# A change to a kernel

A Trainium2 kernel in raw Bass. Each change is traced through the code before it is run; then its result is given, and at the end why.

## The inputs

From the reference program:

~~~python
D_MODEL = 1024
BATCH = 1
SEQ = 256
DEPTH = 2
CHUNK = 64
Q_BLOCK = 128
HEAD_DIM = 64
MEM_LEN = 256
MEM_HEADS = 4
MEM_W = MEM_HEADS * HEAD_DIM
MIX_W = D_MODEL
BR_W = MIX_W - MEM_W
A_HEADS = BR_W // HEAD_DIM
B_HEADS = BR_W // (2 * HEAD_DIM)
LORA_W = 64
LORA_A = 64
N_A = DEPTH // 2
N_B = DEPTH - N_A
A_SHIFT = 3 * BR_W + LORA_W + LORA_A
A_IN = A_SHIFT + BR_W + 2 * MEM_W
B_IN = 2 * BR_W + 2 * MEM_W
NORM_EPS = 1e-6
LNX_EPS = 64e-5
DEPTH_2 = 1
N_META = 16
D_FF = 2816
RET_HEADS = 4
RET_DK = 256
RET_DV = 512
RET_CHUNK = 128
ATT_HEADS = 8
ATT_DH = 128
IDX_HEADS = 8
IDX_DH = 64
TOPK_MAX = 256
DSA_QBLOCK = 32
ROPE_THETA = 10000.0
EPS = 1e-6
RET_QK = RET_HEADS * RET_DK
RET_V = RET_HEADS * RET_DV
ATT_W = ATT_HEADS * ATT_DH
IDX_Q = IDX_HEADS * IDX_DH
IN_SPLITS = (RET_QK, RET_QK, RET_V, RET_V, ATT_W, ATT_W, ATT_W, IDX_Q, IDX_DH, IDX_HEADS, D_MODEL, D_MODEL)
D_IN = sum(IN_SPLITS)
_drawn_inputs = setup_inputs
def setup_inputs(seed=0):
    out = dict(first_inputs(seed))
    for name, value in second_inputs(seed + 1).items():
        if name != "x":
            out[name + "_2"] = value
    return out
def setup_inputs(seed=0):
    import zlib
    import numpy as np
    out = dict(_drawn_inputs(seed))
    spreads = {}
    factors = {'mem_norm': 7.294,
     'b_lam_q1': 2.758,
     'b_lam_k1': 4.443,
     'ffn1_norm_2': 8.0,
     'mix_norm_2': 5.692,
     'ffn2_norm_2': 21.468,
     'final_norm_2': 8.295}
    for name, (base, spread) in spreads.items():
        noise = np.random.default_rng([zlib.crc32(name.encode()), seed]).standard_normal(out[name].shape)
        drawn = base * np.exp(spread * noise) if base else spread * noise
        out[name] = __import__('jax').numpy.asarray(drawn.astype(out[name].dtype))
    for name, factor in factors.items():
        out[name] = (out[name] * factor).astype(out[name].dtype)
    return out
~~~

## The kernel

This version passes the check below. Parts that the changes do not touch are left out, as marked.

~~~python
import math
from contextlib import ExitStack
import numpy as np
import concourse.bass as bass
from concourse import mybir
P = 128
D = 1024
KT = D // P
S = 256
N_META = 16
T = S + N_META
MEM = 256
# ... lines 13 to 24 left out
FF = 2816
FT = FF // P
# ... lines 27 to 40 left out
AKT = [(16, 128), (144, 128), (0, 16)]
# ... lines 42 to 59 left out
def weight_order():
# ... lines 61 to 65 left out
    ffn = lambda n: [(f"ffn{n}_{g}", p, KT) for p in range(FT) for g in ("gate", "up")] \
# ... lines 67 to 91 left out
    at, out = 0, {}
# ... lines 93 to 110 left out
def const_tables():
# ... lines 112 to 117 left out
    key = np.arange(384)[None, :]
    key = np.where(key < 128, key, key - 128)
# ... lines 120 to 147 left out
        self.sem, self.n, self.at = sem, 0, {}
    def up(self, key):
        self.n += 1
        self.at[key] = self.n
        return self.sem, 1
    def past(self, key):
        return self.sem, self.at.get(key, 0) if Signal.counting else self.at[key]
# ... lines 155 to 157 left out
    def up(self, key):
        return self.whole.up((self.name, key))
    def past(self, key):
        return self.whole.past((self.name, key))
# ... lines 162 to 164 left out
    def wait_ge(self, sem, value):
        if self.met.get(sem, 0) < value:
            self.met[sem] = value
            self.engine.wait_ge(sem, value)
# ... lines 169 to 190 left out
STREAM = [(name, p, k0, nk) for name, p, kt in weight_order() for k0, nk in chunks_of(kt)]
# ... lines 192 to 196 left out
FFN_TOK = {1: T, 2: S}
SETS = {ACT.Exp: "natural_log_exp_and_others", ACT.Ln: "natural_log_exp_and_others",
        ACT.Sigmoid: "sigmoid_and_others", ACT.Tanh: "sigmoid_and_others"}
def build(nc, xT, memT, metaT, vecs, tab_a, tab_r, tab_b, lora, w, outT):
    with ExitStack() as ctx:
# ... lines 202 to 204 left out
        def signal(name):
            signals.append(Signal(sem(name)))
            return signals[-1]
# ... lines 208 to 210 left out
        def sb(name, shape, scope=ctx, dt=F32):
            return scope.enter_context(nc.sbuf_tensor(name, shape, dt))
        banks = [ctx.enter_context(nc.psum_tensor(f"bank{i}", [P, 512], F32)) for i in range(8)]
# ... lines 214 to 216 left out
        rstd = sb("rstd", [P, T])
# ... lines 218 to 224 left out
        first = ExitStack()
# ... lines 226 to 231 left out
        ph = ExitStack()
# ... lines 233 to 275 left out
        ph = ExitStack()
# ... lines 277 to 289 left out
        mst1 = [sb(f"mst1{i}", [P, 16], ph) for i in range(2)]
        scb = [sb(f"scb{i}", [P, 2, 384], ph) for i in range(3)]
        ptb = [sb(f"ptb1{i}", [P, 384], ph) for i in range(2)]
        stb = [sb(f"stb{i}", [P, 16], ph) for i in range(4)]
        sb("space", [P, 752], ph)
        splits += [(sb(f"wh0_{i}", [P, WC], ph, F32R), sb(f"wl0_{i}", [P, WC], ph, F32R)) for i in range(N_EXTRA1)]
        ph.close()
# ... lines 297 to 314 stand in the diff
            ph.close()
        iq = sb("iq", [P, 4, S])
        ikm = sb("ikm", [P, 2, T])
        iw = sb("iw", [P, 2, IDX_HEADS])
        score = sb("score", [P, QW])
        mask = sb("mask", [P, QW])
        top8 = sb("top8", [P, 8])
# ... lines 322 to 348 left out
        x2 = lambda k, n_tok: res[:, k, T - n_tok:T]
# ... lines 350 to 392 left out
        w_hi, w_lo, used = signal("weights_hi"), signal("weights_lo"), signal("weights_used")
# ... lines 394 to 402 left out
        inv_e, ed_e = signal("decay_inv"), signal("decay_exp")
        k_sq = signal("key_sq")
        k_norm, bt, ah = steps_of("keys_by_vector", "norm", "b_tilde", "a_hat")
        k_f = signal("key_factor")
# ... lines 407 to 413 left out
        vt_mm, vt_d, bk_mm, bk_d = (signal(n) for n in ("v_turn", "v_tok", "bk_turn", "bk_tok"))
        bon_mm, bon = signal("bonus_mm"), signal("bonus")
        mat_mm, mat_d, wmm, wd, umm, ud, ymm, yd, st_mm, st_d = (signal(n) for n in (
            "mat_mm", "mat", "w_mm", "w", "u_mm", "u", "y_mm", "y", "state_mm", "state"))
        ws_mm, wsd = signal("w_of_state_mm"), signal("w_of_state")
# ... lines 419 to 421 left out
        qm_d, sg, gated = signal("q_mem"), signal("sigmoid"), signal("silu")
        gn_d, gn_sq = signal("gn_centred"), signal("gn_sq")
        gn_g, gn_w, gn = steps_of("gn_by_vector", "gain", "scaled", "y")
        branch = signal("branch_gated")
        mo_sq, mo_y, mo_s, mo_x = (signal(n) for n in ("mix_sq", "mix_y", "mix_scaled", "mix_x"))
        ev1, sil1 = signal("proj1"), signal("silu1")
        lam_a, lam_mm, lam_e, lam_d, lam, sub_d = (signal(n) for n in (
            "lam_mul", "lam_mm", "lam_exp", "lam_diff", "lam", "subln"))
        d_b, d_max, d_neg, d_rec, d_lam, d_mul, d_p, d_r = steps_of(
# ... lines 431 to 436 stand in the diff
            "rope_tables", "rope_cos", "rope_sin", "rope", "idx_k_copied", "idx_k"))
        iw_t, iw_mm, iw_d, sc_mm, sc_r, sc_d = (signal(n) for n in (
            "idx_w_scaled", "idx_w_turn", "idx_w", "score_mm", "score_relu", "score"))
        tk_m, tk_r, mk_a, mk_b, mk = steps_of("topk", "max", "out", "gt", "add", "mask")
        rr_v, rr = signal("ret_rope_mul"), signal("ret_rope")
        rt_s, rt_p, rt_o, rt_sq, rt_sum, rt_c, rt_y = (signal(n) for n in (
            "ret_s", "ret_p", "ret_o", "ret_sq", "ret_sq_sum", "ret_copied", "ret_y"))
        rg_a, rg_s, rg_m, rg_x = (signal(n) for n in ("rg_in", "rg_sig", "rg_mul", "rg_out"))
        g2_m, g2 = signal("gate2_in"), signal("gate2")
        mg_r, mg_a, mg = signal("merge_ret"), signal("merge_att"), signal("merged")
# ... lines 447 to 449 left out
        padded = signal("zero_rows")
        fin, fin_c = signal("final"), signal("final_scaled")
        fin_p = signal("final_by_pool")
        SRC = {
# ... lines 454 to 461 left out
            "hid1": (lambda k: hid[1][0][:, k, :], lambda k: hid[1][1][:, k, :], f_lo, 1),
            "mix": (lambda k: hi_of[T][:, k, :], lambda k: lo_of[T][:, k, :], in_lo, "mix"),
            "mixq": (lambda k: hi_of[T][:, k, QS], lambda k: lo_of[T][:, k, QS], in_lo, "mix"),
            "yg": (lambda k: yh[:, k, :], lambda k: yl[:, k, :], in_lo, "yg"),
            "ya": (lambda k: hi_of[S][:, k, :], lambda k: lo_of[S][:, k, :], in_lo, "ya"),
            "mg": (lambda k: yh[:, k, :], lambda k: yl[:, k, :], in_lo, "mg"),
# ... lines 468 to 473 stand in the diff
            bank = Ring(8)
            tmp = Ring(4)
            split_ring = Ring(N_SPLIT)
            extra, depth = [], [N_SPLIT]
            n_load, n_hi, ready, n_used = [0], [], [], [0]
            last_chunk = {}
# ... lines 480 to 489 left out
            def split_lo():
                n = len(ready)
                if n < len(STREAM):
                    do("w_lo", n, n_hi[n])
                    ready.append(n_hi[n])
                    load_next()
            def weights(name, panel, k0):
                n = n_used[0]
                assert STREAM[n][0:3] == (name, panel, k0), (STREAM[n], name, panel, k0)
                n_used[0] += 1
                lag = 1 if depth[0] > N_SPLIT else 0
                while len(ready) < min(n + depth[0] - lag, len(STREAM)):
                    while len(n_hi) < min(len(ready) + 1 + lag, n + depth[0], len(STREAM)) and split_ring.free:
# ... lines 503 to 580 left out
            def fill(n=1):
                for _ in range(n):
                    if between:
# ... lines 584 to 588 left out
                        src, n_tok, evac = jobs[name](panel)
# ... lines 590 to 624 left out
            def memory_heads(layer, j):
                ps, pts, sts_ = mem_rings[layer]
# ... lines 627 to 1020 left out
            def ffn(n):
# ... lines 1022 to 1029 left out
                def up_evac(panel, b, m):
                    u, f_u_ = tmp.take()
# ... lines 1032 to 1299 left out
        MO = {0: (ybuf0, ysq0, N_META, "pre1"), 1: (ybuf1, ysq1, 0, "ffn1")}
# ... lines 1301 to 1304 left out
        def after(on, events):
            for s, key in events:
                on.wait_ge(*s.past(key))
        def sync_program(sp):
            on = Lane(sp)
            for kind, *a in steps:
                if kind == "load":
                    n, = a
                    name, p, k0, nk = STREAM[n]
                    if n >= N_RAW:
                        on.wait_ge(*w_hi.past(n - N_RAW))
                        on.wait_ge(*w_lo.past(n - N_RAW))
                    sp.dma_start(raws[n % N_RAW][:, 0:nk * P], w[name][p][:, k0 * P:(k0 + nk) * P]).then_inc(
# ... lines 1318 to 1335 left out
        def gpsimd_program(g):
            on = Lane(g)
            for kind, *a in steps:
# ... lines 1339 to 1344 left out
                elif kind == "square_sum":
                    tag, k = a
                    total, ready = square(tag, 0)
                    if k == 1:
                        on.wait_ge(*ready)
                    else:
                        on.wait_ge(*sq_sum.past((tag, k - 1)))
                    tile, ready = square(tag, k)
                    on.wait_ge(*ready)
                    g.tensor_tensor(total, total, tile, ALU.add).then_inc(*sq_sum.up((tag, k)))
                elif kind == "final":
# ... lines 1356 to 1358 left out
                    g.tensor_tensor(x, x, rstd[:, 0:S].unsqueeze(1).broadcast_to([P, 2, S]), ALU.mult).then_inc(
# ... lines 1360 to 1388 left out
                elif kind == "silu" and a[0] == "gate":
                    i = a[1]
                    on.wait_ge(*gated.past(("gate", i)))
                    on.wait_ge(*bon.past(i))
                    g.tensor_scalar(zk[:, i, :], zk[:, i, :], col("lnb", i), None, ALU.add).then_inc(*bon_l.up(i))
# ... lines 1394 to 1403 left out
                elif kind == "ffn_up":
                    n, panel, b, m, t, s, u, f_u_ = a
# ... lines 1406 to 1408 left out
                elif kind == "phase" and a[0] in ("ffn1", "ffn2", "mix", "ret"):
                    on.wait_ge(*used.past(a[1]))
# ... lines 1411 to 1418 left out
                elif kind == "rope":
# ... lines 1420 to 1422 left out
                    g.tensor_tensor(ROPE[fam][2](panel), tmp2[t][:, 0:n_tok], tmp2[s][:, 0:n_tok], ALU.add).then_inc(
                        *rp.up((fam, panel)))
                elif kind == "ret_sum":
# ... lines 1426 to 1431 left out
                    g.tensor_tensor(tmp2[t0][:, 0:S], tmp2[t0][:, 0:S], tmp2[t][:, 0:S], ALU.add).then_inc(
                        *rt_sum.up((h, e)))
                elif kind == "ret_rope":
                    which, h, b1, m1, b, m, t, f_t = a
                    dst, n_tok = (rq, S) if which == "q" else (rk, T)
                    part = [tmp2[i][:, 0:n_tok] for i in t]
                    on.wait_ge(*rr_v.past((which, h, 1)))
                    g.tensor_tensor(dst[:, 2 * h, :], part[0], part[1], ALU.subtract)
                    on.wait_ge(*rr_v.past((which, h)))
                    g.tensor_tensor(dst[:, 2 * h + 1, :], part[2], part[3], ALU.add).then_inc(
                        *rr.up((which, h)))
        def scalar_program(s):
            on = Lane(s)
            loaded = [None]
            def tables(func):
# ... lines 1447 to 1452 stand in the diff
                on.wait_ge(*rs_sum.past(tag))
                s.activation(out, x, ACT.Ln, bias=add).then_inc(*rs_ln.up(tag))
                on.wait_ge(*rs_ln.past(tag))
                s.activation(out, out, ACT.Exp, scale=-0.5).then_inc(*rs.up(tag))
            def sigmoid(out, x, key):
                tables(ACT.Sigmoid)
                s.activation(out, x, ACT.Sigmoid).then_inc(*sg.up(key))
            s.dma_start(cols[:, :], vecs).then_inc(in_cols, 16)
            for kind, *a in steps:
                if kind == "w_hi":
                    n, buf, freed = a
                    nk = STREAM[n][3]
                    on.wait_ge(in_raw[n % N_RAW], 16 * (n // N_RAW + 1))
                    after(on, freed)
                    s.activation(splits[buf][0][:, 0:nk * P], raws[n % N_RAW][:, 0:nk * P], ACT.Copy).then_inc(
                        *w_hi.up(n))
                elif kind == "mem_split":
# ... lines 1470 to 1474 left out
                    for k in range(KT):
                        s.activation((mh1 if layer else mh)[:, k, :], (mem_in1 if layer else mem_in)[:, k, :], ACT.Copy,
# ... lines 1477 to 1485 left out
                elif kind == "x_split":
                    for k in range(KT):
                        on.wait_ge(*xr.past(k // 2))
                        s.activation(xh[:, k, :], sq_x[:, k, :], ACT.Copy, scale=col("pre0", k)).then_inc(
# ... lines 1490 to 1502 left out
                elif kind == "shift":
                    panel, b, n = a
                    on.wait_ge(*used.past(n))
                    on.wait_ge(*kept_d.past(0))
                    s.activation(zdst(panel), banks[b][:, 0:S], ACT.Copy, scale=keep_mu[:, panel:panel + 1]).then_inc(
# ... lines 1508 to 1551 left out
                elif kind == "silu":
                    which, i, b, n, t, freed = a
                    on.wait_ge(*used.past(n))
                    after(on, freed)
                    sigmoid(tmp1[t][:, :], banks[b][:, 0:S], ("0" + which, i))
                elif kind == "qm":
                    j, b, n = a
                    on.wait_ge(*used.past(n))
                    s.activation(qm0[:, j, :], banks[b][:, 0:S], ACT.Copy).then_inc(*qm_d.up(j))
# ... lines 1561 to 1581 left out
                elif kind == "ed_end":
                    for i in range(BT):
                        on.wait_ge(*ed_e.past(i))
                    s.activation(ed_end[:, :], ed[:, :, 0, CH:CH + 1], ACT.Copy, scale=math.exp(-MID)).then_inc(
# ... lines 1586 to 1598 left out
                elif kind == "v_tok":
                    c, part, b, freed = a
                    on.wait_ge(*vt_mm.past((c, part)))
                    on.wait_ge(*used.past(STREAM.index(("w_mem0", 3, 0, KT))))
                    s.activation(vtok[:, c, part * 384:(part + 1) * 384], banks[b][:, 0:384], ACT.Copy).then_inc(
                        *vt_d.up((c, part)))
                elif kind == "bk_tok":
                    which, part, b, freed = a
                    on.wait_ge(*bk_mm.past((which, part)))
                    s.activation((btok, ktok)[which][:, part * 384:(part + 1) * 384], banks[b][:, 0:384],
                                 ACT.Copy).then_inc(*bk_d.up((which, part)))
                elif kind == "w":
# ... lines 1611 to 1614 left out
                    s.activation(wu_w[:, p, :], banks[b][:, 0:BT * HD], ACT.Copy).then_inc(*wd.up((c, p)))
                elif kind == "u":
                    c, p, b, freed = a
                    on.wait_ge(*umm.past((c, p)))
                    s.activation(wu_u[:, p, :], banks[b][:, 0:BT * HD], ACT.Copy, scale=-1.0).then_inc(
                        *ud.up((c, p)))
                elif kind == "y":
                    c, i, b, freed = a
                    on.wait_ge(*ymm.past((c, i)))
                    s.activation(ysb[:, i, c * CH:(c + 1) * CH], banks[b][:, 0:CH], ACT.Copy).then_inc(
# ... lines 1625 to 1641 left out
                elif kind == "mem_b":
# ... lines 1643 to 1645 left out
                    s.activation(MEMQ[layer][3][pt][:, :, :], banks[b][:, :].rearrange("p (k q) -> p k q", k=2),
                                 ACT.Copy).then_inc(*mpt.up((layer, h)))
# ... lines 1648 to 1655 left out
                elif kind == "branch0":
                    j, = a
                    on.wait_ge(*used.past(LAST_H0))
# ... lines 1659 to 1661 left out
                elif kind == "branch":
                    i, = a
                    on.wait_ge(*used.past(LAST_PRE1))
# ... lines 1665 to 1667 left out
                elif kind == "mo_evac":
                    layer, panel, b, n = a
                    on.wait_ge(*used.past(n))
# ... lines 1671 to 1677 left out
                elif kind == "mo_split":
                    layer, k = a
                    lo, tag = MO[layer][2:4]
# ... lines 1681 to 1683 left out
                    for i in (k, k + 1):
                        s.activation((x1_hi if layer else xh)[:, i, :], res[:, i, lo:T], ACT.Copy, scale=col(tag, i)).then_inc(
                            *in_hi.up((tag, i)))
                elif kind == "mo_sq":
                    layer, = a
                    lo, tag = MO[layer][2:4]
                    for k in range(KT):
                        s.activation(sqr[:, k, 0:T - lo], res[:, k, lo:T], ACT.Square).then_inc(*sq_a.up((tag, k)))
# ... lines 1692 to 1695 left out
                elif kind == "phase":
                    on.wait_ge(*used.past(a[1]))
                elif kind == "kv_split":
                    for k in range(KT):
                        on.wait_ge(*in_lo.past(("pre1", k)))
                        s.activation(kh[:, k, :], x1(k), ACT.Copy, scale=col("kvn", k)).then_inc(
# ... lines 1702 to 1707 left out
                elif kind == "dif_p":
# ... lines 1709 to 1711 left out
                    for c in range(2):
                        for t, (lo, hi) in enumerate(((0, P), (P, 384))):
                            n = 2 * c + t
                            last = s.activation(scb[pb][:, c, lo:hi], scb[pb][:, c, lo:hi], ACT.Exp,
                                                bias=stb[st][:, 4 + n:5 + n], accum_out=stb[st][:, 8 + n:9 + n])
                    last.then_inc(*d_exp.up(h))
                elif kind == "dif_t":
# ... lines 1719 to 1721 left out
                    s.activation(ptb[pt][:, :], banks[b][:, 0:384], ACT.Copy).then_inc(*d_pt.up(h))
# ... lines 1723 to 1731 left out
                elif kind == "silu1":
                    which, i, t, f_t = a
                    buf = gm1 if which == "gm" else gate1
                    on.wait_ge(*ev1.past((which, i)))
                    after(on, f_t)
                    sigmoid(tmp1[t][:, :], buf[:, i, :], ("1" + which, i))
# ... lines 1738 to 1749 stand in the diff
                elif kind == "next_split":
                    tag, panel, m_in = a
                    n_tok = NEXT_TOK[tag]
                    on.wait_ge(*f_res.past((tag, panel)))
                    if NEXT[tag] is not None:
                        on.wait_ge(*used.past(m_in))
                        s.activation(hi_of[n_tok][:, panel, :], x2(panel, n_tok), ACT.Copy,
                                     scale=col(NEXT[tag], panel)).then_inc(*in_hi.up((NEXT[tag], panel)))
                    if panel % 2 == 0:
                        s.activation(sqr[:, panel, 0:n_tok], x2(panel, n_tok), ACT.Square).then_inc(
                            *sq_a.up((NEXT[tag] or "final", panel)))
                elif kind == "final_scale":
                    k, = a
                    on.wait_ge(*squarer("final", k).past(("final", k)))
                    s.activation(x1(k), x1(k), ACT.Copy, scale=col("final", k)).then_inc(*fin_c.up(k))
# ... lines 1765 to 1772 left out
                elif kind == "ret_o":
# ... lines 1774 to 1776 left out
                    s.activation(tmp2[t][:, 0:S], banks[b][:, 0:S], ACT.Square).then_inc(*rt_sq.up((h, e)))
# ... lines 1778 to 1781 left out
                elif kind == "rg":
# ... lines 1783 to 1786 left out
                    s.activation(tmp2[g][:, 0:S], tmp2[t][:, 0:S], ACT.Sigmoid).then_inc(*rg_s.up(panel))
                elif kind == "rg_split":
                    panel, t, g, yb = a
                    on.wait_ge(*rg_x.past(panel))
                    s.activation(yh[:, panel, :], tmp2[t][:, 0:S], ACT.Copy, scale=1.0).then_inc(
# ... lines 1792 to 1798 left out
                elif kind == "att_s":
# ... lines 1800 to 1802 left out
                    for j, (q0, n, wd_) in enumerate(QT):
                        c = slice(QO[j], QO[j] + wd_)
# ... lines 1805 to 1807 left out
                elif kind == "att_t":
# ... lines 1809 to 1811 left out
                    s.activation(pr[pt][:, 0:384], banks[ba][:, 0:384], ACT.Copy)
                    s.activation(pr[pt][0:16, 384:PW], banks[bb][0:16, 0:S], ACT.Copy).then_inc(*at_pt.up(h))
                elif kind == "att_o":
                    h, pt, b, freed, m_in = a
                    on.wait_ge(*at_o.past(h))
                    on.wait_ge(*used.past(m_in))
                    s.activation(hi_of[S][:, h, :], banks[b][:, 0:S], ACT.Copy, scale=1.0).then_inc(*in_hi.up(("ya", h)))
                elif kind == "merged_split":
                    panel, m_ro = a
                    on.wait_ge(*mg.past(panel))
                    on.wait_ge(*used.past(m_ro))
                    s.activation(yh[:, panel, :], merged[:, panel, :], ACT.Copy, scale=1.0).then_inc(
# ... lines 1824 to 1833 stand in the diff
                if kind == "w_lo":
                    n, buf = a
                    c = slice(0, STREAM[n][3] * P)
                    hi, lo = splits[buf]
                    on.wait_ge(*w_hi.past(n))
                    v.tensor_tensor(lo[:, c], raws[n % N_RAW][:, c], hi[:, c].bitcast(F32),
                                    ALU.subtract).then_inc(*w_lo.up(n))
                elif kind == "constants":
# ... lines 1842 to 1845 left out
                    v.tensor_scalar(keep_mu, cols[:, COL["mu"]:COL["mu"] + Z_TILES], -1.0, 1.0, ALU.mult, ALU.add)
                    v.tensor_scalar(keep_ka, cols[:, COL["ka"]:COL["ka"] + BT], -1.0, 1.0, ALU.mult, ALU.add).then_inc(
                        *kept_d.up(0))
                elif kind == "mem_split":
                    layer, = a
                    hi, lo = (mh1, ml1) if layer else (mh, ml)
                    for k in range(KT):
                        on.wait_ge(*in_hi.past((f"mem{layer}", k)))
                        v.scalar_tensor_tensor(lo[:, k, :], (mem_in1 if layer else mem_in)[:, k, :],
                                               col(f"memn{layer}", k),
                                               hi[:, k, :].bitcast(F32), ALU.mult, ALU.subtract).then_inc(
                            *in_lo.up((f"mem{layer}", k)))
                elif kind == "km":
                    layer, panel, b, n = a
                    on.wait_ge(*used.past(n))
# ... lines 1861 to 1863 left out
                elif kind == "tok":
                    fam, panel, b, n, t, freed = a
                    n_tok, scale, tag = TOK[fam][0:3]
                    on.wait_ge(*used.past(n))
# ... lines 1868 to 1871 left out
                elif kind == "x_sq":
# ... lines 1873 to 1877 left out
                    for n in (4, 2, 1):
                        v.tensor_tensor(sq_x[:, 0:n, :], sq_x[:, 0:n, :], sq_x[:, n:2 * n, :], ALU.add).then_inc(
# ... lines 1880 to 1882 left out
                elif kind == "x_split":
                    on.wait_ge(*rs.past("x0"))
                    for j in range(KT // 2 + 1):
                        if j < KT // 2:
                            two = slice(2 * j, 2 * j + 2)
                            v.tensor_tensor(sq_x[:, two, :], res[:, two, N_META:T],
                                            rstd[:, 0:S].unsqueeze(1).broadcast_to([P, 2, S]), ALU.mult).then_inc(
# ... lines 1890 to 1895 left out
                elif kind == "shift":
# ... lines 1897 to 1899 left out
                    v.scalar_tensor_tensor(dst[:, 1:S], banks[b][:, 0:S - 1], col("mu", panel), dst[:, 1:S], ALU.mult,
                                           ALU.add).then_inc(*z.up(panel))
# ... lines 1902 to 1916 left out
                elif kind == "key_b":
                    i, t, t2, b, freed = a
                    ka = tmp1[t][:, :]
                    on.wait_ge(*rs_sum.past(f"key{i}"))
                    v.tensor_scalar(ka, banks[b][:, 0:S], 1e-12, None, ALU.max).then_inc(*rs_max.up(f"key{i}"))
                    on.wait_ge(*rs.past(f"key{i}"))
# ... lines 1923 to 1938 left out
                elif kind == "lane":
# ... lines 1940 to 1947 left out
                    v.tensor_tensor(lanes[:, 0:s, s + 1:BLK], lanes[:, 0:s, s + 1:BLK], prod, ALU.add).then_inc(
# ... lines 1949 to 1958 left out
                elif kind == "lanes_out":
                    on.wait_ge(*ln.past(BLK - 2))
                    on.wait_ge(*used.past(STREAM.index(("w_mem0", 3, 0, KT))))
# ... lines 1962 to 2018 left out
                elif kind == "gn_b":
# ... lines 2020 to 2027 left out
                    v.tensor_tensor(y2, y2, flat2(pair(zk, j)), ALU.add).then_inc(*gn.up(j))
# ... lines 2029 to 2057 left out
                elif kind == "branch0":
                    j, = a
                    c = slice(2 * j, 2 * j + 2)
                    on.wait_ge(*used.past(LAST_H0))
# ... lines 2062 to 2064 left out
                elif kind == "branch":
                    i, = a
                    if i < BT:
                        on.wait_ge(*d_r.past(i))
                        on.wait_ge(*sil1.past(("gate", i)))
                        v.tensor_tensor(rh1[:, i, :], rh1[:, i, :], gate1[:, i, :], ALU.mult).then_inc(*branch.up(i))
                    for k in ([i - 1] if 0 < i < BT - 1 else [i - 1, i] if i == BT - 1 else [i] if i else []):
                        on.wait_ge(*used.past(LAST_PRE1))
# ... lines 2073 to 2080 left out
                elif kind == "mo_add":
# ... lines 2082 to 2085 left out
                    v.tensor_tensor(y2, y2, rstd[:, 0:S].unsqueeze(1).broadcast_to([P, 2, S]), ALU.mult).then_inc(
                        *mo_s.up((layer, k)))
                    on.wait_ge(*mo_s.past((layer, k)))
                    v.tensor_tensor(r2, r2, y2, ALU.add).then_inc(*mo_x.up((layer, k)))
                elif kind == "mo_split":
                    layer, k = a
                    lo, tag = MO[layer][2:4]
                    hi, lo_ = (x1_hi, x1_lo) if layer else (xh, xl)
                    for i in (k, k + 1):
                        on.wait_ge(*in_hi.past((tag, i)))
                        v.scalar_tensor_tensor(lo_[:, i, :], res[:, i, lo:T], col(tag, i),
                                               hi[:, i, :].bitcast(F32), ALU.mult, ALU.subtract).then_inc(
# ... lines 2098 to 2101 left out
                elif kind == "phase":
                    on.wait_ge(*used.past(a[1]))
                elif kind == "proj1":
                    which, i, b, n = a
                    dst, extra = P1[which]
                    on.wait_ge(*used.past(n))
# ... lines 2108 to 2127 left out
                elif kind == "dif_s":
# ... lines 2129 to 2133 left out
                    v.scalar_tensor_tensor(pb[:, c, :], tab("dist"), -slopes[h], banks[b][:, 0:384], ALU.mult,
                                           ALU.add).then_inc(*d_b.up((h, c)))
# ... lines 2136 to 2139 left out
                elif kind == "dif_p":
# ... lines 2141 to 2149 left out
                    for t, (lo, hi) in enumerate(((0, P), (P, 384))):
                        v.tensor_scalar(pb[:, 0, lo:hi], pb[:, 0, lo:hi], st[:, 12 + t:13 + t], None,
# ... lines 2152 to 2154 left out
                        last = v.scalar_tensor_tensor(pb[:, 0, lo:hi], pb[:, 1, lo:hi], st[:, 14 + t:15 + t],
                                                      pb[:, 0, lo:hi], ALU.mult, ALU.add)
                    last.then_inc(*d_p.up(h))
                elif kind == "dif_n":
                    h, t, r, f_r, ob, b, freed = a
                    on.wait_ge(*rs.past(f"dif{h}"))
                    on.wait_ge(*sub_d.past(0))
                    v.scalar_tensor_tensor(rh1[:, h, :], banks[ob][:, 0:S], subln, tmp1[r][:, :], ALU.mult,
# ... lines 2163 to 2174 stand in the diff
                    v.tensor_tensor(gate, gate, tmp2[u][:, c], ALU.mult).then_inc(*f_x.up((n, panel)))
                elif kind == "residual":
                    tag, panel, b, m = a
                    on.wait_ge(*used.past(m))
                    n_tok = NEXT_TOK[tag]
                    x = x2(panel, n_tok)
# ... lines 2181 to 2186 stand in the diff
                    tag, panel, m_in = a
                    n_tok = NEXT_TOK[tag]
                    x = x2(panel, n_tok)
                    if NEXT[tag] is not None:
                        on.wait_ge(*in_hi.past((NEXT[tag], panel)))
                        on.wait_ge(*used.past(m_in))
# ... lines 2193 to 2199 left out
                elif kind == "rope":
# ... lines 2201 to 2203 left out
                    on.wait_ge(*used.past(m))
                    on.wait_ge(*ropes.past(0))
                    after(on, f_t)
                    c = slice(0, n_tok)
                    v.tensor_tensor(tmp2[t][:, c], banks[b][:, c], cos, ALU.mult).then_inc(*rp_a.up((fam, panel)))
                    after(on, f_s_)
                    v.tensor_tensor(tmp2[s_][0:64, c], banks[b][64:128, c], sin[0:64, :], ALU.mult)
                    v.tensor_tensor(tmp2[s_][64:128, c], banks[b][0:64, c], sin[64:128, :], ALU.mult).then_inc(
# ... lines 2212 to 2219 left out
                elif kind == "idx_w":
                    b, m, t, f_t = a
                    times_rms(tmp2[t][:, 0:S], b, m, "mix", S, f_t).then_inc(*iw_t.up(0))
                elif kind == "rope_tables":
# ... lines 2224 to 2226 left out
                    v.tensor_tensor(six, six, rstd[:, :].unsqueeze(1).broadcast_to([P, 6, T]), ALU.mult).then_inc(
# ... lines 2228 to 2234 left out
                elif kind == "score":
# ... lines 2236 to 2240 left out
                    for j, (q0, n, wd_) in enumerate(QT):
                        c = slice(QO[j], QO[j] + wd_)
                        src = (score if h else tabb("adm"))[0:n, c]
# ... lines 2244 to 2246 left out
                elif kind == "choose":
# ... lines 2248 to 2259 left out
                    else:
                        v.tensor_scalar(mask[0:n, c], s, 0.7 * TAKEN, -BIG, ALU.is_gt, ALU.mult).then_inc(*mk_a.up(j))
                        on.wait_ge(*mk_a.past(j))
                        v.tensor_tensor(mask[0:n, c], mask[0:n, c], tabb("adm")[0:n, c], ALU.add).then_inc(*mk_b.up(j))
                        on.wait_ge(*mk_b.past(j))
                        v.memset(mask[0:n, QO[j]:QO[j] + N_META], 0.0).then_inc(*mk.up(j))
                elif kind == "ret_rope":
                    which, h, b1, m1, b2, m2, t, f_t = a
                    on.wait_ge(*used.past(m1))
                    on.wait_ge(*used.past(m2))
# ... lines 2270 to 2276 left out
                    v.tensor_tensor(tmp2[t[1]][:, c], banks[b2][:, c], sin, ALU.mult).then_inc(*rr_v.up((which, h, 1)))
# ... lines 2278 to 2280 left out
                    v.tensor_tensor(tmp2[t[3]][:, c], banks[b1][:, c], sin, ALU.mult).then_inc(*rr_v.up((which, h)))
# ... lines 2282 to 2295 left out
                elif kind == "ret_n":
                    h, outs, yb, r, f_r, b, freed = a
                    on.wait_ge(*rs.past(f"ret{h}"))
                    for e in range(4):
                        on.wait_ge(*rt_c.past((h, e)))
                        v.tensor_tensor(yr[yb][:, e, :], yr[yb][:, e, :], tmp2[r][:, 0:S], ALU.mult).then_inc(
                            *rt_y.up((h, e)))
                elif kind == "rg":
                    panel, b, m, t, f_t, g, f_g_, yb = a
                    y = tmp2[t][:, 0:S]
                    times_rms(y, b, m, "mix", S, f_t).then_inc(*rg_a.up(panel))
                elif kind == "rg_mul":
# ... lines 2308 to 2313 left out
                    v.tensor_tensor(y, y, tmp2[g][:, 0:S], ALU.mult).then_inc(*rg_x.up(panel))
# ... lines 2315 to 2320 left out
                elif kind == "gate2":
                    panel, b, m = a
                    dst = (merged if panel < 8 else gatt)[:, panel % 8, :]
                    times_rms(dst, b, m, "mix", S).then_inc(*g2_m.up(panel))
                elif kind == "ret_out":
                    panel, b, m = a
                    on.wait_ge(*used.past(m))
# ... lines 2328 to 2330 left out
                elif kind == "att_s":
# ... lines 2332 to 2338 left out
                    v.scalar_tensor_tensor(pb[:, :], banks[b][:, 0:QW], 128 ** -0.5, mask[:, :], ALU.mult,
                                           ALU.add).then_inc(*at_m.up(h))
# ... lines 2341 to 2353 left out
                elif kind == "att_o":
                    h, pt, b, freed, m_in = a
                    on.wait_ge(*in_hi.past(("ya", h)))
                    on.wait_ge(*used.past(m_in))
                    v.tensor_tensor(lo_of[S][:, h, :], banks[b][:, 0:S], hi_of[S][:, h, :].bitcast(F32), ALU.subtract).then_inc(
                        *in_lo.up(("ya", h)))
                elif kind == "att_out":
                    panel, b, m = a
                    on.wait_ge(*used.past(m))
# ... lines 2363 to 2367 left out
                    v.tensor_tensor(merged[:, panel, :], merged[:, panel, :], gatt[:, panel, :], ALU.add).then_inc(
                        *mg.up(panel))
                elif kind == "merged_split":
                    panel, m_ro = a
                    on.wait_ge(*in_hi.past(("mg", panel)))
                    on.wait_ge(*used.past(m_ro))
                    v.tensor_tensor(yl[:, panel, :], merged[:, panel, :], yh[:, panel, :].bitcast(F32),
                                    ALU.subtract).then_inc(*in_lo.up(("mg", panel)))
                elif kind == "final":
                    on.wait_ge(*rs.past("final"))
                    for k in range(0, 6, 2):
                        on.wait_ge(*fin_c.past(k + 1))
                        x = res[:, k:k + 2, N_META:T]
                        v.tensor_tensor(x, x, rstd[:, 0:S].unsqueeze(1).broadcast_to([P, 2, S]), ALU.mult).then_inc(
                            *fin.up(k))
        def tensor_program(pe):
# ... lines 2384 to 2388 left out
            for kind, *a in steps:
                if kind == "mm":
                    n, buf, b, freed, src, kt, n_tok = a
                    k0, nk = STREAM[n][2:4]
                    hi, lo = splits[buf]
                    x_hi, x_lo, ready, tag = SRC[src]
# ... lines 2395 to 2401 stand in the diff
                        pe.matmul(ps, hi[:, c], x_lo(k), start=False, stop=False)
                        on.wait_ge(*w_lo.past(n))
                        last = pe.matmul(ps, lo[:, c], x_hi(k), start=False, stop=(k == kt - 1))
                    last.then_inc(*used.up(n))
                elif kind == "mm_group":
                    group, part, first, last_part = a
                    for n, buf, b, freed, src, n_tok in group:
# ... lines 2409 to 2411 left out
                    for k in part:
                        for n, buf, b, freed, src, n_tok in group:
                            hi, lo = splits[buf]
                            x_hi, x_lo, ready, tag = SRC[src]
                            ps, c = banks[b][:, 0:n_tok], slice(k * P, (k + 1) * P)
                            on.wait_ge(*ready.past((tag, k // 2 if tag == "y0" else k)))
                            pe.matmul(ps, hi[:, c], x_hi(k), start=(first and k == part[0]), stop=False)
                            pe.matmul(ps, hi[:, c], x_lo(k), start=False, stop=False)
                            on.wait_ge(*w_lo.past(n))
                            end = last_part and k == part[-1]
                            last = pe.matmul(ps, lo[:, c], x_hi(k), start=False, stop=end)
                            if end:
                                last.then_inc(*used.up(n))
# ... lines 2425 to 2526 left out
                elif kind == "v_tok":
                    c, part, b, freed = a
# ... lines 2529 to 2533 left out
                    last.then_inc(*vt_mm.up((c, part)))
                elif kind == "bk_tok":
                    which, part, b, freed = a
# ... lines 2537 to 2776 left out
                elif kind == "att_t":
# ... lines 2778 to 2781 left out
                    for j in range(2):
                        for k in range(j + 1):
                            at, k0 = k * S + (j - k) * P, AKT[k][0]
# ... lines 2785 to 2883 left out
~~~

## The check

Each version is built for the chip and then run in the instruction-level simulator with its race detector on. The run must end, and the outputs must be finite and agree with the reference within bounds. A version can fail by a data race, a semaphore race, a deadlock, NaN or inf, wrong values, a read of memory that it has not written, or a refusal by the build. The simulator fills memory that was never written with NaN and refuses most reads of bytes that still belong to an earlier tile.

## Change 1, to the kernel above

~~~diff
--- before.py
+++ after.py
@@ -297,18 +297,20 @@
         first.close()
         tb = sb("tb", [P, W_B])
         sb("before_x2", [P, 48])
-        x2_hi, x2_lo = (sb(n, [P, 2624], dt=F32R) for n in ("x2h", "x2l"))
+        x2_both = sb("x2", [P, 2, 2624], dt=F32R)
+        x2_hi, x2_lo = x2_both[:, 0, :], x2_both[:, 1, :]
         rows = lambda buf, at, row, n: buf[:, at:at + KT * row].rearrange("p (k t) -> p k t", k=KT)[:, :, 0:n]
         hi_of = {S: rows(x2_hi, 0, S, S), T: rows(x2_hi, 48, 320, T)}
         lo_of = {S: rows(x2_lo, 0, S, S), T: rows(x2_lo, 48, 320, T)}
         x1_hi, x1_lo = rows(x2_hi, 0, 320, T), rows(x2_lo, 0, 320, T)
         tmp2 = [sb(f"tmp2{i}", [P, T]) for i in range(7)]
-        hid = {}
+        hid, hid_both = {}, {}
         for n in (1, 2):
             ph = ExitStack()
             sb(f"before_hid{n}", [P, {1: 16, 2: 16}[n]], ph)
             n_tok, row = FFN_TOK[n], {1: 320, 2: 256}[n]
-            hid[n] = [sb(f"h{part}{n}", [P, FT, row], ph, F32R)[:, :, 0:n_tok] for part in "hl"]
+            hid_both[n] = sb(f"hid{n}", [P, 2, FT, row], ph, F32R)
+            hid[n] = [hid_both[n][:, part, :, 0:n_tok] for part in range(2)]
             sb(f"after_hid{n}", [P, {1: 80, 2: 80}[n]], ph)
             splits += [(sb(f"wh{n}_{i}", [P, WC], ph, F32R), sb(f"wl{n}_{i}", [P, WC], ph, F32R))
                        for i in range(N_EXTRA)]
@@ -431,6 +433,7 @@
             "dif_by_vector", "bias", "max", "neg", "rec", "lam", "mul", "p", "r")
         d_s, d_tr, d_o = steps_of("dif_by_tensor", "s", "turn", "o")
         d_exp, d_pt, d_sq = steps_of("dif_by_scalar", "exp", "pt", "sq")
+        half_copied, both = signal("second_half"), signal("halves_added")
         f_g, f_s, f_u, f_gs, f_x, f_hi, f_lo, f_res = (signal(n) for n in (
             "ffn_gate", "ffn_sig", "ffn_up", "ffn_silu", "ffn_mul", "ffn_hi", "ffn_lo", "residual"))
         ropes, rp_a, rp_b, rp, ikc, ikm_d = (signal(n) for n in (
@@ -468,6 +471,8 @@
             "ffn2": (lambda k: hi_of[S][:, k, :], lambda k: lo_of[S][:, k, :], in_lo, "ffn2"),
             "hid2": (lambda k: hid[2][0][:, k, :], lambda k: hid[2][1][:, k, :], f_lo, 2),
         }
+        HALVES = {"ffn2": lambda k: x2_both[:, :, k * S:(k + 1) * S], "hid2": lambda k: hid_both[2][:, :, k, :]}
+        halves = lambda tag, panel: tag == "ffn2" and panel > 0
         def schedule():
             steps = []
             do = lambda *step: steps.append(step)
@@ -1447,6 +1452,10 @@
                 if SETS[func] != loaded[0]:
                     s.preload_act_table_set(SETS[func])
                     loaded[0] = SETS[func]
+            def second_half(key, t, b, n, freed):
+                on.wait_ge(*used.past(n))
+                after(on, freed)
+                s.activation(tmp2[t][:, 0:S], banks[b][:, S:2 * S], ACT.Copy).then_inc(*half_copied.up(key))
             def rsqrt(tag, out, x, add=eps):
                 tables(ACT.Ln)
                 on.wait_ge(*const_d.past(0))
@@ -1738,12 +1747,16 @@
                 elif kind == "ffn_gate":
                     n, panel, b, m, t, f_t, g, f_g_ = a
                     tables(ACT.Sigmoid)
+                    if halves(f"ffn{n}", panel):
+                        second_half(("gate", panel), t, b, m, f_t)
                     on.wait_ge(*f_g.past((n, panel)))
                     after(on, f_g_)
                     c = slice(0, FFN_TOK[n])
                     s.activation(tmp2[g][:, c], tmp2[t][:, c], ACT.Sigmoid).then_inc(*f_s.up((n, panel)))
                 elif kind == "ffn_up":
                     n, panel, b, m, t, g, u, f_u_ = a
+                    if halves(f"ffn{n}", panel):
+                        second_half(("up", panel), u, b, m, f_u_)
                     on.wait_ge(*f_x.past((n, panel)))
                     s.activation(hid[n][0][:, panel, :], tmp2[t][:, 0:FFN_TOK[n]], ACT.Copy).then_inc(
                         *f_hi.up((n, panel)))
@@ -1824,10 +1837,15 @@
                         *in_hi.up(("mg", panel)))
         def vector_program(v):
             on = Lane(v)
-            def times_rms(out, b, n, tag, n_tok, freed=()):
+            def times_rms(out, b, n, tag, n_tok, freed=(), key=None):
                 on.wait_ge(*used.past(n))
                 on.wait_ge(*rs.past(tag))
                 after(on, freed)
+                if key:
+                    on.wait_ge(*half_copied.past(key))
+                    v.tensor_tensor(out, out, banks[b][:, 0:S], ALU.add).then_inc(*both.up(key))
+                    on.wait_ge(*both.past(key))
+                    return v.tensor_tensor(out, out, rstd[:, 0:n_tok], ALU.mult)
                 lo = N_META if tag == "mix" else 0
                 return v.tensor_tensor(out, banks[b][:, 0:n_tok], rstd[:, lo:lo + n_tok], ALU.mult)
             for kind, *a in steps:
@@ -2163,12 +2181,14 @@
                                            ALU.mult).then_inc(*d_r.up(h))
                 elif kind == "ffn_gate":
                     n, panel, b, m, t, f_t, g, f_g_ = a
-                    times_rms(tmp2[t][:, 0:FFN_TOK[n]], b, m, f"ffn{n}", FFN_TOK[n], f_t).then_inc(*f_g.up((n, panel)))
+                    times_rms(tmp2[t][:, 0:FFN_TOK[n]], b, m, f"ffn{n}", FFN_TOK[n], f_t,
+                              halves(f"ffn{n}", panel) and ("gate", panel)).then_inc(*f_g.up((n, panel)))
                 elif kind == "ffn_up":
                     n, panel, b, m, t, g, u, f_u_ = a
                     c = slice(0, FFN_TOK[n])
                     gate = tmp2[t][:, c]
-                    times_rms(tmp2[u][:, c], b, m, f"ffn{n}", FFN_TOK[n], f_u_).then_inc(*f_u.up((n, panel)))
+                    times_rms(tmp2[u][:, c], b, m, f"ffn{n}", FFN_TOK[n], f_u_,
+                              halves(f"ffn{n}", panel) and ("up", panel)).then_inc(*f_u.up((n, panel)))
                     on.wait_ge(*f_s.past((n, panel)))
                     v.tensor_tensor(gate, gate, tmp2[g][:, c], ALU.mult).then_inc(*f_gs.up((n, panel)))
                     on.wait_ge(*f_gs.past((n, panel)))
@@ -2181,6 +2201,10 @@
                     if tag == "mix":
                         v.tensor_tensor(x, x, banks[b][:, 0:n_tok], ALU.add).then_inc(*f_res.up((tag, panel)))
                     else:
+                        if tag == "ffn2":
+                            v.scalar_tensor_tensor(x, banks[b][:, S:2 * S], 0.5, x, ALU.mult, ALU.add).then_inc(
+                                *both.up(("down", panel)))
+                            on.wait_ge(*both.past(("down", panel)))
                         v.scalar_tensor_tensor(x, banks[b][:, 0:n_tok], 0.5, x, ALU.mult, ALU.add).then_inc(
                             *f_res.up((tag, panel)))
                 elif kind == "next_split":
@@ -2395,7 +2419,17 @@
                     ps = banks[b][:, 0:n_tok]
                     on.wait_ge(*w_hi.past(n))
                     after(on, freed)
-                    for k in range(k0, k0 + nk):
+                    for k in range(k0, k0 + nk) if src in HALVES else ():
+                        c = slice((k - k0) * P, (k - k0 + 1) * P)
+                        on.wait_ge(*ready.past((tag, k)))
+                        two = banks[b][:, :].rearrange("p (a t) -> p a t", a=2)
+                        if k < kt - 1:
+                            pe.matmul(two, hi[:, c], HALVES[src](k), start=(k == 0), stop=False)
+                        on.wait_ge(*w_lo.past(n))
+                        last = pe.matmul(ps, lo[:, c], x_hi(k), start=False, stop=False)
+                        if k == kt - 1:
+                            last = pe.matmul(two, hi[:, c], HALVES[src](k), start=False, stop=True)
+                    for k in range(k0, k0 + nk) if src not in HALVES else ():
                         c = slice((k - k0) * P, (k - k0 + 1) * P)
                         on.wait_ge(*ready.past((tag, k // 2 if tag == "y0" else k)))
                         pe.matmul(ps, hi[:, c], x_hi(k), start=(k == 0), stop=False)
~~~

### Trace

1. The hunks, in order.
   - Buffers: `x2h`/`x2l` become one `x2` of `[P, 2, 2624]`, and `hid[n]` becomes two views of `hid_both[n]`, `[P, 2, FT, row]`.
   - Signals: `half_copied` and `both` are added.
   - `HALVES` covers "ffn2" and "hid2". `halves()` is true for ffn2 gate/up panels above 0.
   - Scalar: `second_half` copies `banks[b][:, S:2*S]` into `tmp2`, in `ffn_gate` and `ffn_up`.
   - Vector: `times_rms` gains `key`, both ffn steps pass it, and `residual` for "ffn2" adds the bank's second half first.
   - Tensor: `mm` has a second loop with 512-column matmuls into `two`.

2. Layout and space. Before, x2 took 2 × 2624 × 4 = 20992 bytes per partition; the joined tensor takes the same. For hid2, 2 × 22 × 256 × 4 = 45056 bytes, also unchanged. hid1, 2 × 22 × 320 × 4 = 56320 bytes, is equal too. The pools do not grow.

3. Do the views name the same bytes? `hi_of[S] = rows(x2_hi, 0, S, S)` puts panel k at columns 256k to 256k+255 of half 0. `x2_both[:, :, k * S:(k + 1) * S]` gives that range in both halves: k=0 is 0..255, k=4 is 1024..1279, k=7 is 1792..2047, below 2624. The T views use offset 48 and row 320, ending at 48 + 2560 = 2608. For hid2 row = 256 = n_tok, so `hid_both[2][:, :, k, :]` is `[P, 2, 256]`, with half 0 written through `hid[2][0][:, panel, :]`. The names agree up to k=21.

4. Legality of the wide matmul. Moving operand `[P, 2, 256]` has 512 columns, with partitions from dim 0 and later steps of 2624 or 5632 elements inside the row. The output is 512 fp32 = 2048 bytes, one bank. The Trainium skill's PSUM page allows up to 512 output columns in one bank, so the shape is at the limit and inside it.

5. Accumulation for ffn2, kt=8, one bank, assuming k0=0.
   - k=0: `two` with start=True overwrites all 512 columns and sets their bits. Then `lo` × x_hi adds on columns 0..255.
   - k=4: both add.
   - k=7: the first `if` is skipped, `lo` adds, then `two` adds with stop=True.
   Each k gets hi·x_hi in the first half, hi·x_lo in the second and lo·x_hi in the first, once each. For hid2, kt=22, k=0 is not the last, so start is never lost. A middle chunk starts with start=False, and its final instruction is the `lo` matmul, which is `last`. In the final chunk k=21 makes `last` the wide matmul. Matmuls complete in program order per the Trainium skill's TensorE page, so `used.up(n)` covers every read of the weights and every bank write.

6. Are both moving halves ready? `ready` is `in_lo` for ffn2 and `f_lo` for hid2. Vector's visible ffn2 lo split waits `in_hi.past(...)` first, so the lo event implies hi. For hid2 the writer of lo is left out, but the old code read the same x_hi and x_lo after this same wait. Weights: `w_hi.past(n)` precedes the loop, and `w_lo.past(n)` precedes each `lo` read.

7. Gate evacuation, panel 1. Scalar waits `used.past(m)` and `freed`, copies columns 256..511 to `tmp2[t]`, then increments `half_copied`. Vector waits used, rs, freed and `half_copied.past(key)` before reading `banks[b][:, 0:S]`. Could ScalarE and VectorE read one bank together? The `half_copied` wait precedes the vector read, so no collision. Vector adds in place, increments `both`, waits on it, and multiplies by `rstd[:, 0:256]`; the old offset for this tag was 0. Sigmoid follows `f_g`.

8. Reuse of the bank. If its release is the evacuation event `f_g` or `f_u`, that event follows the vector's wait on the scalar copy, so it covers both readers. The release lines are left out.

9. Reuse of `tmp2`. The scalar engine now writes first, where vector did. `second_half` calls `after(on, freed)` with the same list vector used, `f_t` or `f_u_`, so the earlier readers named there are also finished for scalar. Whether those lists are complete for another engine is decided in left-out lines; nothing printed leaves one out.

10. Can the engines wait in a circle? In `ffn_gate`: scalar copy, vector `f_g`, scalar sigmoid. In `ffn_up`: scalar copy, vector `f_u`, vector waits `f_s` from the earlier gate step, `f_x`, scalar hi copy. In neither does scalar wait for vector's event before providing the copy. `used.past(m)` needs w_hi and w_lo steps, which `weights` emits ahead of the matmul. No cycle appears.

11. Signals. `half_copied` is incremented only by scalar, with keys ("gate", p) and ("up", p) for p=1..21, 42 in all. `both` is incremented only by vector, those 42 plus 8 "down" keys, 50 in all, each waited on at once. One in-order incrementer each, so no foreign increment can meet a wait. The full count of semaphores cannot be formed.

12. Residual for ffn2: x += 0.5·second half, wait `both`, x += 0.5·first half, then `f_res`. Squares and the final scale wait `f_res`. ffn1 and mix remain on the old path, and their sources are not in `HALVES`.

13. Does the producer match each evacuation? Panel 0 of ffn2 is evacuated without a second half, so it must come through `mm_group`, which still adds hi·x_lo into columns 0..255. Panels above 0 must come through `mm`. The emitting lines are left out. `mm_group` reads weights at `k * P` with no k0, while `mm` handles chunks, so a 22-tile down panel with several chunks does not suit the group. The `panel > 0` test fits a gate/up pair as the group. A larger group would leave panel 1's upper half unwritten by it; no printed line shows this.

14. Weighing. Products, sums, bank order and signal order all close on printed lines. The riskiest access is scalar's read of `banks[b][:, S:2*S]` beside vector's read of the same bank, closed by `on.wait_ge(*half_copied.past(key))`. The remaining doubt is the unseen group membership. The forecast is a pass.

Verdict before the run: it passes the check (chance of passing: 84 in 100).

### Result

The version passed the check. It also gave the right result on a Trainium2 chip.

## Why change 1 passed

A near version was refused by the build:

~~~text
AssertionError: scalar_tensor_tensor: in0 and in1 cannot both be in PSUM; an instruction reads at most one non-scalar input from PSUM (copy one to SBUF first)
  line 2841, in build: @block.vector
  line 2843, in _: vector_program(nc.vector)
  line 2176, in vector_program: times_rms(tmp2[t][:, 0:FFN_TOK[n]], b, m, f"ffn{n}", FFN_TOK[n], f_t,
  line 1837, in times_rms: v.scalar_tensor_tensor(out, banks[b][:, 0:S], 1.0, banks[b][:, S:2 * S], ALU.mult, ALU.add).then_inc(
~~~

From that version to this one:

~~~diff
--- before.py
+++ after.py
@@ -434,5 +434,5 @@
         d_s, d_tr, d_o = steps_of("dif_by_tensor", "s", "turn", "o")
         d_exp, d_pt, d_sq = steps_of("dif_by_scalar", "exp", "pt", "sq")
-        both = signal("halves_added")
+        half_copied, both = signal("second_half"), signal("halves_added")
         f_g, f_s, f_u, f_gs, f_x, f_hi, f_lo, f_res = (signal(n) for n in (
             "ffn_gate", "ffn_sig", "ffn_up", "ffn_silu", "ffn_mul", "ffn_hi", "ffn_lo", "residual"))
@@ -1453,4 +1453,8 @@
                     s.preload_act_table_set(SETS[func])
                     loaded[0] = SETS[func]
+            def second_half(key, t, b, n, freed):
+                on.wait_ge(*used.past(n))
+                after(on, freed)
+                s.activation(tmp2[t][:, 0:S], banks[b][:, S:2 * S], ACT.Copy).then_inc(*half_copied.up(key))
             def rsqrt(tag, out, x, add=eps):
                 tables(ACT.Ln)
@@ -1744,4 +1748,6 @@
                     n, panel, b, m, t, f_t, g, f_g_ = a
                     tables(ACT.Sigmoid)
+                    if halves(f"ffn{n}", panel):
+                        second_half(("gate", panel), t, b, m, f_t)
                     on.wait_ge(*f_g.past((n, panel)))
                     after(on, f_g_)
@@ -1750,4 +1756,6 @@
                 elif kind == "ffn_up":
                     n, panel, b, m, t, g, u, f_u_ = a
+                    if halves(f"ffn{n}", panel):
+                        second_half(("up", panel), u, b, m, f_u_)
                     on.wait_ge(*f_x.past((n, panel)))
                     s.activation(hid[n][0][:, panel, :], tmp2[t][:, 0:FFN_TOK[n]], ACT.Copy).then_inc(
@@ -1835,6 +1843,6 @@
                 after(on, freed)
                 if key:
-                    v.scalar_tensor_tensor(out, banks[b][:, 0:S], 1.0, banks[b][:, S:2 * S], ALU.mult, ALU.add).then_inc(
-                        *both.up(key))
+                    on.wait_ge(*half_copied.past(key))
+                    v.tensor_tensor(out, out, banks[b][:, 0:S], ALU.add).then_inc(*both.up(key))
                     on.wait_ge(*both.past(key))
                     return v.tensor_tensor(out, out, rstd[:, 0:n_tok], ALU.mult)
~~~

The easiest break was joining the bank's two halves. The wide and narrow matmuls together leave hi·x_hi plus lo·x_hi in columns 0 to 255 and hi·x_lo in columns 256 to 511. The near version added them in one vector instruction, `v.scalar_tensor_tensor(out, banks[b][:, 0:S], 1.0, banks[b][:, S:2 * S], ALU.mult, ALU.add)`. The message names that line: in0 and in1 are both in PSUM. The deciding rule, one non-scalar PSUM input per instruction, comes from the message. The Trainium skill's PSUM page states it for VectorE and says the second input is read as zeros without an error; the near version on a chip was not run.

The passing version first copies one half on ScalarE: `s.activation(tmp2[t][:, 0:S], banks[b][:, S:2 * S], ACT.Copy)`. Vector then runs `v.tensor_tensor(out, out, banks[b][:, 0:S], ALU.add)`, with one PSUM input and one SBUF input. `on.wait_ge(*half_copied.past(key))` makes the copied value ready and also keeps the two engines off the same bank at once. The second half's copy waits for `used.past(n)` and for the temporary's `freed` list. In the "ffn2" residual, the other operand `x` lies in `res`, which is SBUF, so each of its two additions also takes a single PSUM input.

The trace in hindsight. The forecast was right. Steps 5 and 7 carried it: the sum over k, and the `half_copied` wait before vector's read. Step 7 never tested how many PSUM inputs the vector instruction takes, which is the rule that refused the near version. Step 12 is inexact: "Squares and the final scale wait `f_res`". Scalar's printed `final_scale` waits on `squarer("final", k).past(("final", k))`, and reaches `f_res` through the square. The recounted 42 and 50 increments and the byte sums hold. Steps 8, 9 and 13 rested on left-out lines for bank release, `freed` lists and group membership. The pass shows no fault there in the simulator, and the chip run gave the right result. It also leaves no doubt that the semaphore count in step 11 fits.

To carry over. When a change splits a sum over two halves of a PSUM bank, count the PSUM tensor inputs of each vector instruction that joins them. If one half is copied out by another engine, find the wait that orders the copy before the vector read of that bank.
